# A change to a kernel

A Trainium2 kernel in raw Bass. Each change is traced through the code before it is run; then its result is given, and at the end why.

## The inputs

From the reference program:

~~~python
D_MODEL = 1024
BATCH = 1
SEQ = 2048
DEPTH = 2
DEC_BATCH = 8
DEC_SEQ = 8
PAST_LEN = 16384
PAGE_SIZE = 128
N_PAIRS = DEPTH // 2
GLA_HEADS = 4
GLA_DK = D_MODEL // 16
GLA_DV = D_MODEL // 8
GLA_RANK = 16
GLA_TAU = 16.0
RET_HEADS = 4
RET_DK = D_MODEL // 16
RET_DV = D_MODEL // 8
AB_CHUNK = 64
ROPE_BASE = 10000.0
GDN_HEADS = 8
GDN_DK = D_MODEL // 8
GDN_DV = D_MODEL // 8
CONV_W = 4
CONV_CH = GDN_HEADS * (2 * GDN_DK + GDN_DV)
GDN_CHUNK = 64
EPS = 1e-6
kernel_name = "hybrid_gla_retnet_gdn_adaln_step"
F32 = jnp.float32
_drawn_inputs = setup_inputs
def setup_inputs(seed: int = 0) -> dict:
    key = jax.random.key(seed)
    ks = jax.random.split(key, 24)
    nrm = jax.random.normal
    n_ab = 2 * GLA_HEADS * GLA_DK + 2 * GLA_HEADS * GLA_DV + GLA_RANK + 2 * RET_HEADS * RET_DK + 2 * RET_HEADS * RET_DV
    w_ab = GLA_HEADS * GLA_DV + RET_HEADS * RET_DV
    n_c = CONV_CH + GDN_HEADS * GDN_DV + 2 * GDN_HEADS
    w_c = GDN_HEADS * GDN_DV
    dt = jnp.exp(jax.random.uniform(ks[20], (N_PAIRS, GDN_HEADS), minval=np.log(1e-3), maxval=np.log(1e-1)))
    return {
        "x_prompt": nrm(ks[0], (BATCH, SEQ, D_MODEL), F32),
        "x_sample": nrm(ks[1], (DEC_BATCH, DEC_SEQ, D_MODEL), F32),
        "state_gla": 0.1 * nrm(ks[2], (N_PAIRS, DEC_BATCH, GLA_HEADS, GLA_DK, GLA_DV), F32),
        "state_ret": 0.1 * nrm(ks[3], (N_PAIRS, DEC_BATCH, RET_HEADS, RET_DK, RET_DV), F32),
        "state_delta": 0.1 * nrm(ks[4], (N_PAIRS, DEC_BATCH, GDN_HEADS, GDN_DK, GDN_DV), F32),
        "state_conv": nrm(ks[5], (N_PAIRS, DEC_BATCH, CONV_W - 1, CONV_CH), F32),
        "c_prompt": nrm(ks[6], (BATCH, D_MODEL), F32),
        "c_sample": nrm(ks[7], (DEC_BATCH, D_MODEL), F32),
        "w_ada": nrm(ks[8], (DEPTH, D_MODEL, 3 * D_MODEL), F32) * D_MODEL ** -0.5,
        "b_ada": 0.02 * nrm(ks[9], (DEPTH, 3 * D_MODEL), F32),
        "g_pre": 1.0 + 0.02 * nrm(ks[10], (DEPTH, D_MODEL), F32),
        "g_post": 1.0 + 0.02 * nrm(ks[11], (DEPTH, D_MODEL), F32),
        "w_in_ab": nrm(ks[12], (N_PAIRS, D_MODEL, n_ab), F32) * D_MODEL ** -0.5,
        "w_gla_gate_up": nrm(ks[13], (N_PAIRS, GLA_RANK, GLA_HEADS * GLA_DK), F32) * GLA_RANK ** -0.5,
        "b_gla_gate": 0.1 * nrm(ks[14], (N_PAIRS, GLA_HEADS * GLA_DK), F32),
        "g_norm_gla": 1.0 + 0.02 * nrm(ks[15], (N_PAIRS, GLA_DV), F32),
        "g_norm_ret": 1.0 + 0.02 * nrm(ks[16], (N_PAIRS, RET_DV), F32),
        "w_out_ab": nrm(ks[17], (N_PAIRS, w_ab, D_MODEL), F32) * w_ab ** -0.5,
        "w_in_c": nrm(ks[18], (N_PAIRS, D_MODEL, n_c), F32) * D_MODEL ** -0.5,
        "conv_c": nrm(ks[19], (N_PAIRS, CONV_W, CONV_CH), F32) * CONV_W ** -0.5,
        "a_log_c": jnp.log(jax.random.uniform(ks[21], (N_PAIRS, GDN_HEADS), minval=1.0, maxval=16.0)),
        "dt_bias_c": dt + jnp.log(-jnp.expm1(-dt)),
        "g_norm_c": 1.0 + 0.02 * nrm(ks[22], (N_PAIRS, GDN_DV), F32),
        "w_out_c": nrm(ks[23], (N_PAIRS, w_c, D_MODEL), F32) * w_c ** -0.5,
    }
def setup_inputs(seed=0):
    import zlib
    import numpy as np
    out = dict(_drawn_inputs(seed))
    spreads = {}
    factors = {'g_post': 3.959, 'g_norm_gla': 5.89, 'g_norm_ret': 5.768, 'g_norm_c': 7.105}
    for name, (base, spread) in spreads.items():
        noise = np.random.default_rng([zlib.crc32(name.encode()), seed]).standard_normal(out[name].shape)
        drawn = base * np.exp(spread * noise) if base else spread * noise
        out[name] = __import__('jax').numpy.asarray(drawn.astype(out[name].dtype))
    for name, factor in factors.items():
        out[name] = (out[name] * factor).astype(out[name].dtype)
    return out
~~~

## The kernel

This version passes the check below. Parts that the changes do not touch are left out, as marked.

~~~python
from contextlib import ExitStack
import numpy as np
import concourse.bass as bass
from concourse import mybir
F32 = mybir.dt.float32
BF16, F16 = mybir.dt.bfloat16, mybir.dt.float16
ALU = mybir.AluOpType
ACT = mybir.ActivationFunctionType
P = 128
D = 1024
KT = D // P
BLK = 512
TPB = BLK // P
NSEQ, LSEQ = 8, 8
NS = NSEQ * LSEQ
# ... lines 16 to 18 left out
DV = 128
DKA = 64
PAIRS = H // 2
TAU = 16.0
N_AB, N_C = 3088, 4112
CONV = 4
NCH = 24
HB = 64
# ... lines 27 to 33 stand in the diff
    f = np.float32
    t = {"ident": np.eye(P, dtype=f), "swap": np.eye(P, dtype=f)[i ^ 32]}
# ... lines 36 to 42 stand in the diff
    for s in (1, *LEVELS):
        t[f"pick{s}"] = -((half_c // s % 2 == 1) & (half_r // s == half_c // s - 1)).astype(f)
    t["reset"] = np.broadcast_to((np.arange(BLK) % P != 0).astype(f), (P, BLK))
    t["reset_s"] = np.broadcast_to((np.arange(NS) % LSEQ != 0).astype(f), (P, NS))
    t["seq"] = (r // LSEQ == np.arange(NSEQ)[None, :]).astype(f)
    sel = np.zeros((P, P), f)
    sel[[0, HB]] = 1
    t["sel"] = sel
    sel_s = np.zeros((P, NS), f)
    for e in range(2):
        sel_s[e * HB + 1 + np.arange(NS) // LSEQ, np.arange(NS)] = 1
    t["sel_s"] = sel_s
    lg = np.log1p(-(2.0 ** (-5.0 - np.arange(4))))
    head = np.stack([2 * g + i // DKA for g in range(2)], 1)
    l = lg[head]
    n = np.arange(P) + 1.0
    mid = P / 2
    dq = np.exp(l[:, :, None] * (n - mid)) * DKA ** -0.5
    dk = np.exp(-l[:, :, None] * (n - mid))
    t["dec"] = np.concatenate([dq, dk], 1).reshape(P, -1).astype(f)
    ns = np.arange(NS) % LSEQ + 1.0
    dq = np.exp(l[:, :, None] * ns) * DKA ** -0.5
    dk = np.exp(-l[:, :, None] * ns)
    t["dec_s"] = np.concatenate([dq, dk], 1).reshape(P, -1).astype(f)
    t["retd"] = np.exp(l * mid).astype(f)
    t["retd_s"] = np.exp(l * LSEQ).astype(f)
    inv = f(10000.0) ** (-(np.arange(32, dtype=f)) / f(32))
    pos = np.concatenate([np.arange(seq), PAST + np.arange(NS) % LSEQ]).astype(f)
    ang = (inv[i % 32][:, None] * pos[None, :]).astype(f)
    sign = np.where(i % 64 < 32, -1.0, 1.0)[:, None]
    rot = np.stack([np.cos(ang.astype(np.float64)), sign * np.sin(ang.astype(np.float64))], 1).astype(f)
    return {k: t[k] for k in TABLE_ORDER}, np.ascontiguousarray(rot)
TABLE = {}
# ... lines 76 to 119 left out
def load_tables(eng, sem, dst, names, table_d):
    at = 0
    for c0, w in runs(names):
        eng.dma_start(dst[:, at:at + w], table_d[:, c0:c0 + w]).then_inc(sem, 16)
        at += w
def runs(names):
    out = []
    for n in names:
        c0, w = TABLE[n]
        if out and sum(out[-1]) == c0:
            out[-1] = (out[-1][0], out[-1][1] + w)
        else:
            out.append((c0, w))
    return out
# ... lines 134 to 145 left out
class Cond:
# ... lines 147 to 165 left out
        src = self.io["w_ada"][self.layer].rearrange("(k p) n -> p k n", p=P)[:, :, n * 512:(n + 1) * 512]
# ... lines 167 to 170 left out
        src = self.io["w_ada"][self.layer].rearrange("(k p) n -> p k n", p=P)
# ... lines 172 to 186 left out
        before = [i for i in range(j) if self.psM[i] is self.psM[j]]
# ... lines 188 to 221 left out
    def take(self, act):
        act.wait_ge(self.modtr, 1)
        act.activation(self.modT[:, self.layer], self.psT[:, 0:16 * C9].rearrange("p (k c) -> p k c", c=C9), ACT.Copy
# ... lines 225 to 235 left out
    def gates(self, act, js=range(4)):
        for j in js:
            act.wait_ge(self.spread, j + 1)
            dst, rows = (self.gp, P) if j < 2 else (self.gs, NS)
            act.activation(dst[:, (j % 2) * 512:(j % 2 + 1) * 512], self.psG[j][0:rows, :], ACT.Copy).then_inc(self.gate_ready, 1)
# ... lines 241 to 245 left out
class Prep:
# ... lines 247 to 268 left out
    def load(self, sp, t, par, n):
        src = self.xp[bass.ts(t, P), :] if n == P else self.xs
# ... lines 271 to 309 left out
    def raw_low(self, act, t):
        act.wait_ge(self.tr, t + 1)
        dst = self.room[:, 0:4, t * P:(t + 1) * P]
        act.activation(dst, self.pst[0][:].rearrange("p (k n) -> p k n", n=P), ACT.Copy).then_inc(self.hf_a, 1)
    def raw_high(self, dve, t):
        dve.wait_ge(self.tr, t + 1)
        dst = self.room[:, 4:8, t * P:(t + 1) * P]
        dve.tensor_copy(dst, self.pst[1][:].rearrange("p (k n) -> p k n", n=P)).then_inc(self.hf_v, 1)
    def first_low(self, act, modT_ready, m_a, m_v, hi):
# ... lines 319 to 325 left out
        def upper(k):
            act.wait_ge(m_v if k % 2 else m_a, k // 2 + 1)
            act.activation(h[0][:, k, :], raw[:, k, :], ACT.Copy).then_inc(hi, 1)
# ... lines 329 to 393 left out
    def split_hi(self, act, t, low, col, n, room):
# ... lines 395 to 397 left out
        act.activation(room[0][:, :, col:col + n], self.hf[:, :, 0:n], ACT.Copy).then_inc(self.hi_done, 1)
# ... lines 399 to 402 left out
class Weights:
    def __init__(self, nc, ph, src, units, slots, stage=None, place=None):
        self.src, self.units, self.slots = src.rearrange("(k p) n -> p k n", p=P), units, slots
        if place is None:
            self.w = [ph.sb("w_hi", [P, KT, src.shape[1]], F16), ph.sb("w_lo", [P, KT, src.shape[1]], F16)]
        self.place = place or (lambda e, c0, m: self.w[e][:, :, c0:c0 + m])
# ... lines 409 to 411 left out
    def load(self, eng, u):
        if u < len(self.units):
            c0, m = self.units[u]
            wait(eng, self.lo_done, u - self.slots + 1)
            eng.dma_start(self.stage[u % self.slots][:, :, 0:m], self.src[:, :, c0:c0 + m]).then_inc(self.stage_in[u % self.slots], 16)
    def hi(self, act, u, load=True):
        if load:
            self.load(act, u + self.slots - 1)
        if u < len(self.units):
            c0, m = self.units[u]
            act.wait_ge(self.stage_in[u % self.slots], 16 * (u // self.slots + 1))
            act.activation(self.place(0, c0, m), self.stage[u % self.slots][:, :, 0:m], ACT.Copy).then_inc(self.hi_done, 1)
    def lo(self, eng, u):
        if u < len(self.units):
            c0, m = self.units[u]
            eng.wait_ge(self.hi_done, u + 1)
            eng.tensor_tensor(self.place(1, c0, m), self.stage[u % self.slots][:, :, 0:m], self.place(0, c0, m),
                              ALU.subtract).then_inc(self.lo_done, 1)
class RowWeights:
    def __init__(self, ph, src, keep, stage, free):
        self.src, self.stage, self.free = src, stage, free
# ... lines 433 to 442 left out
    def hi(self, act, u):
# ... lines 444 to 446 left out
        act.activation(self.w[0][:, self.at(u), :], self.stage[u % 2], ACT.Copy).then_inc(self.hi_done, 1)
# ... lines 448 to 450 left out
def halves(room):
    k = room.shape[1]
    flat = room[:].rearrange("p k n -> p (k n)")
    return [flat.bitcast(dt).rearrange("p (k e n) -> p k e n", e=2, k=k)[:, :, e] for e, dt in enumerate((BF16, F16))]
PASSES = ((0, 0), (0, 1), (1, 0))
def product(nc, dst, lhs, rhs, before=lambda k: None):
    for k in range(KT):
        before(k)
        for i, (a, b) in enumerate(PASSES):
            last = nc.tensor.matmul(dst, lhs(a, k), rhs(b, k), start=(k == 0 and i == 0), stop=(k == KT - 1 and i == len(PASSES) - 1))
    return last
def phase_in_ab(nc, io, modT, seq):
# ... lines 463 to 465 left out
    tab0 = io["raw"].enter_context(nc.sbuf_tensor("tab0", [P, width(first_names)], F32))
# ... lines 467 to 471 left out
    tv = {**table_views(tab0, first_names), **table_views(tab, names)}
# ... lines 473 to 490 left out
    RING, G = 4, 15 + 4 * TPB
    bank = ph.banks([f"b{i}" for i in range(RING)])
    pst = ph.banks(["t0", "t1"])
    psM = ph.banks(["m0", "m1"])
    tab_in, first_in, small_in, out = ph.sem("tab_in"), ph.sem("first_in"), ph.sem("small_in"), ph.sem("out")
    UNITS = [(1536, 16)] + [(c0 + i * P, P) for c0 in (0, 1552, 512, 2064, 1024, 2576) for i in range(4)]
# ... lines 497 to 500 left out
    def chan_at(c0):
        return c0 if c0 < 512 else (1024 if c0 == 1536 else 512 + c0 - 1552)
    def place(e, c0, m):
        for i, t0 in enumerate(TOKCOL):
            if t0 <= c0 < t0 + 512:
                return w_tok[e][:, i, :, c0 - t0:c0 - t0 + m]
        return w_chan[e][:, :, chan_at(c0):chan_at(c0) + m]
    weights = Weights(nc, ph, io["w_in_ab"], UNITS, 2, place=place)
    cs_in = ph.sem("cs_in")
    mm, evac = ph.sem("mm"), ph.sem("evac")
# ... lines 511 to 514 left out
    prep = Prep(nc, ph, 0, io["x_prompt"], io["x_sample"], modT, tv["ident"], nt, pst, io["keep32"], raw_next)
# ... lines 516 to 547 left out
    def _(sp):
# ... lines 549 to 572 left out
        def outputs(b, n, tiles, next_loads):
# ... lines 574 to 584 left out
            if n == BLK:
                sp.dma_start(io["dec0"][:, bass.ds(b * TPB, TPB), :], dec[:]).then_inc(out, 16)
# ... lines 587 to 595 left out
            if n == NS:
                for j in range(2):
                    sp.wait_ge(evac, RING + b * G + (12, 17)[j])
# ... lines 599 to 605 left out
            for j in range(4 * tiles):
                i, tc = divmod(j, tiles)
                sp.wait_ge(evac, RING + b * G + 15 + j + 1)
# ... lines 609 to 613 left out
        def rot_load(b, n):
            sp.wait_ge(r_done, b)
            sp.dma_start(cs[:, :, 0:n], io["rot"][:, :, bass.ds(b * BLK, n)]).then_inc(cs_in, 16)
# ... lines 617 to 624 left out
        sp.wait_ge(mm, G * nb)
# ... lines 626 to 665 left out
    def _(act):
# ... lines 667 to 669 left out
        act.activation(cT[:], bank[3][:, 0:KT * C9].rearrange("p (k c) -> p k c", c=C9), ACT.Copy).then_inc(cT_ready, 1)
# ... lines 671 to 685 left out
        act.sem_inc(evac, RING)
# ... lines 687 to 692 left out
        def groups(b, n, next_square, first=False, rows_at={}):
            chain.turn(2 * b)
            for q, g in enumerate(order(n)):
                src = bank[q % RING]
                act.wait_ge(mm, b * G + q + 1)
                if g == 0:
                    wait(act, centred, b)
                    wait(act, decays, b)
                    act.activation(glr[:, 0:n], src[0:16, 0:n], ACT.Copy).then_inc(evac, 1)
                elif g < 5:
                    if g == 1:
                        act.wait_ge(u_free, b + 1)
                    act.activation(u[:, g - 1, 0:n], src[:, 0:n], ACT.Copy).then_inc(evac, 1)
                elif g < 7:
                    act.activation(y[:, g - 5, 0:n], src[:, 0:n], ACT.Identity, bias=bgu[:, g - 5:g - 4]).then_inc(evac, 1)
                elif g < 11:
                    if g == 7:
                        act.wait_ge(r_free, b + 1)
                    act.activation(r[:, g - 7, 0:n], src[:, 0:n], ACT.Copy).then_inc(evac, 1)
                elif g < 15:
                    act.wait_ge(u_done, b + 1)
                    act.activation(rs[:, g - 11, 0:n], src[:, 0:n], ACT.Copy).then_inc(evac, 1)
                else:
                    j = g - 15
                    act.wait_ge(vz_out[j % 4], 16 * (b * TPB + j // 4 + 1))
                    act.activation(vz[:, j % 4, :], src[:], ACT.Copy if j < (2 * TPB if n == BLK else 1) else ACT.Silu).then_inc(evac, 1)
                if g == 6:
                    act.wait_ge(evac, RING + b * G + 7)
# ... lines 721 to 759 left out
    def _(dve):
# ... lines 761 to 773 left out
        dve.wait_ge(tab_in, 16 * len(runs(names)))
# ... lines 775 to 780 left out
        def work(b, n, next_tiles):
# ... lines 782 to 814 left out
            dve.wait_ge(evac, RING + b * G + (15 if n == BLK else 16))
# ... lines 816 to 825 left out
            else:
                dve.tensor_tensor(r[:, :, 0:n], r[:, :, 0:n], tv["dec_s"].rearrange("p (g n) -> p g n", n=NS), ALU.mult).then_inc(r_done, 1)
# ... lines 828 to 836 left out
    def _(pe):
        pe.wait_ge(first_in, 16 * len(runs(first_names)))
# ... lines 839 to 849 left out
        pe.wait_ge(tab_in, 16 * len(runs(names)))
        pe.wait_ge(small_in, 32)
        seen = set()
        def need(unit):
            if unit not in seen:
                seen.add(unit)
                pe.wait_ge(weights.lo_done, unit + 1)
# ... lines 857 to 859 left out
        def groups(b, n, next_tiles, first=False):
# ... lines 861 to 863 left out
            for q, g in enumerate(order(n)):
                dst = bank[q % RING]
                before = q if q >= RING else RING - G + max(j for j in range(G) if j % RING == q)
                pe.wait_ge(evac, b * G + before + 1)
                if g < 5 or 7 <= g < 11:
                    c0, m, unit = chan(g)
# ... lines 870 to 873 left out
                elif g < 7:
                    if g == 5:
                        pe.wait_ge(evac, RING + b * G + 1)
                    last = nc.tensor.matmul(dst[:, 0:n], wgu[:, (g - 5) * P:(g - 4) * P], glr[:, 0:n], start=True, stop=True)
                elif g < 15:
                    if g == 11:
                        pe.wait_ge(evac, RING + b * G + 11)
# ... lines 881 to 924 left out
        src = src_p[bass.ts(t, P), :] if n == P else src_s
# ... lines 926 to 928 left out
        dst = self.dst_p[bass.ts(t, P), :] if n == P else self.dst_s
# ... lines 930 to 1005 left out
class Early:
    def __init__(self, nc, ph, src, raw, x, xn, banks, mhalf, ident, modT, modT_ready):
        self.nc, self.src, self.raw, self.x, self.xn, self.banks = nc, src, raw, x, xn, banks
# ... lines 1009 to 1028 left out
    def norm(self, act, t):
        act.wait_ge(self.rsd, t + 1)
        act.activation(self.xn, self.x, ACT.Copy, scale=self.rs[:, t:t + 1]).then_inc(self.xnd, 1)
# ... lines 1032 to 1042 left out
    def scale_low(self, act):
# ... lines 1044 to 1050 left out
        for k in range(KT):
# ... lines 1052 to 1054 left out
            act.activation(self.h[0][:, k, :], self.tmp[k % 4], ACT.Copy).then_inc(self.hi, 1)
# ... lines 1056 to 1075 left out
def phase_mix_ab(nc, io, seq):
    stage_next = io["stage_next"] = io["keep"].enter_context(nc.sbuf_tensor("stage_next", [P, KT, 512], F32))
    ph = Phase(nc, "mixab")
    nt = seq // P
    names = ["incl", "incl_s", "seq", "eye_h"]
    tab = ph.sb("tab", [P, width(names)])
    tv = {**io["first_tables"], **table_views(tab, names)}
# ... lines 1083 to 1092 left out
    S = ph.sb("S", [P, PAIRS, DV])
# ... lines 1094 to 1104 left out
    tab_in, gate_in, gn_in, oT_hi = s("tab_in"), s("gate_in"), s("gn_in"), s("oT_hi")
# ... lines 1106 to 1127 left out
    cond = Cond(nc, ph, 1, io, io["modT"], [a[:] for a in ring], mod[:], gpre, gpost, qk[1][:].rearrange("p g n -> p (g n)"),
                z[1][0:NS].rearrange("p h d -> p (h d)"), cT, tv["ident"], tv["sel"], tv["sel_s"],
                (kv1, y0, y1), o_even, (o_odd, y0, y1, o_even))
    early = Early(nc, ph, io["x1"], io["raw_next"], v[1][:].rearrange("p h d -> p (h d)"), exn[:], sbank, fin.mhalf[:, 0:1],
                  tv["ident"], io["modT"][:, 1], cond.modT_ready)
# ... lines 1133 to 1142 left out
    def load_tile(sp, t, par, n):
        tok = bass.ts(t, P) if n == P else slice(seq, seq + NS)
# ... lines 1145 to 1147 left out
        if n == P:
            sp.dma_start(dec[par][:], io["dec0"][:, bass.ds(t, 1), :].rearrange("p o c -> p (o c)")).then_inc(tile_in[par], 16)
# ... lines 1150 to 1152 left out
    def _(sp):
        sp.sem_inc(tile_in[0], 64)
        load_tables(sp, tab_in, tab, names, io["table"])
# ... lines 1156 to 1192 left out
        for unit, stage in enumerate(stages):
# ... lines 1194 to 1236 left out
    def _(act):
        def ktok_copy(t, n):
            act.wait_ge(turned, t + 1)
            wait(act, kv_done, t)
            act.activation(ktok[0:n], kv0[0:n, :].rearrange("p (g c) -> p g c", g=PAIRS), ACT.Copy).then_inc(ktok_ready, 1)
        def oT_copy(t, n):
            act.wait_ge(o_turned, t + 1)
            wait(act, fin.yp, 2 * t)
            for i in range(2):
                last = act.activation(fin.oT_hi[:, 4 * i:4 * i + 4, 0:n], turned_o(i, n), ACT.Copy, scale=gn[:, i:i + 1])
# ... lines 1247 to 1291 left out
    def _(dve):
        dve.wait_ge(tab_in, 16 * len(runs(names)))
        dve.wait_ge(init, 1)
        chain = Steps(dve, dve_chain)
        def mask(t):
            dve.wait_ge(scored, t + 1)
            wait(dve, o_done, t)
            for e in range(2):
                b4 = sbank[e][:].rearrange("p (g c) -> p g c", g=PAIRS)
                for r0 in (0, DKA):
                    rows = slice(r0, r0 + DKA)
                    last = dve.tensor_tensor(sc[e][rows, :, r0:P], b4[rows, :, r0:P],
                                             bc(tv["incl"][rows, r0:P].unsqueeze(1), [DKA, PAIRS, P - r0]), ALU.mult)
# ... lines 1305 to 1368 left out
        def by_sequence(p):
            dve.tensor_tensor(vm[p % 2][:], bc(v[0][0:NS, 2 * p:2 * p + 2, :].rearrange("n h d -> n (h d)").unsqueeze(1), [NS, NSEQ, 2 * DV]),
                              bc(tv["seq"][0:NS, :].unsqueeze(2), [NS, NSEQ, 2 * DV]), ALU.mult).then_inc(vm_ready, 1)
# ... lines 1372 to 1376 left out
        for e in range(2):
            b4 = sbank[e][0:NS, 0:PAIRS * NS].rearrange("p (g c) -> p g c", g=PAIRS)
            last = dve.tensor_tensor(sc[e][0:NS, :, 0:NS], b4, bc(tv["incl_s"][0:NS, 0:NS].unsqueeze(1), [NS, PAIRS, NS]), ALU.mult)
# ... lines 1380 to 1385 left out
        src = lambda h: head(obank, h)[0:NS]
# ... lines 1387 to 1393 left out
        for p in range(PAIRS):
            dve.wait_ge(kv_done, nt + p + 1)
            for i, kv in enumerate((kv0, kv1)):
# ... lines 1397 to 1407 left out
        dve.tensor_copy(eye2.rearrange("p (e c) -> p e c", e=2), bc(tv["eye_h"].unsqueeze(1), [P, 2, HB])).then_inc(eye_ready, 1)
# ... lines 1409 to 1412 left out
    def _(pe):
        ident = tv["ident"]
# ... lines 1415 to 1493 left out
        dst = lambda e, p: obank[e][0:NS, p * P:(p + 1) * P]
# ... lines 1495 to 1512 left out
        for p in range(PAIRS):
# ... lines 1514 to 1516 left out
            for i, kv in enumerate((kv0, kv1)):
# ... lines 1518 to 1526 left out
        pe.wait_ge(cond.gate_ready, 4)
        fin.project_sample(pe, nt)
        pe.wait_ge(eye_ready, 1)
        fin.both_halves(pe, nt, eye2)
    ph.end()
def first_chunks(io):
    return io["raw_next"][:].rearrange("p k n -> p (k n)")[:, 0:NCH * P].rearrange("p (c n) -> p c n", c=NCH)
# ... lines 1534 to 1540 stand in the diff
    stages, rows = in_c_stages(io["stage_next"])
    weights = Weights(nc, ph, io["w_in_c"], UNITS, 2, stages)
    W = weights.w
    taps = ph.sb("taps", [P, NCH, CONV])
    ub = [ph.sb(f"ub{i}", [P, CONV - 1 + BLK]) for i in range(2)]
    acc = [ph.sb(f"acc{i}", [P, BLK]) for i in range(2)]
    so = [rows[:, i * BLK:(i + 1) * BLK] for i in range(2)]
    rows_s = weights.stage[0][:].rearrange("p k n -> p (k n)")
    zb = [io["stage_next"][:].rearrange("p k n -> p (k n)")[:, 3 * D + i * 512:3 * D + (i + 1) * 512] for i in range(2)]
    halo = ph.sb("halo", [P, NCH, CONV - 1])
    ab = ph.sb("ab", [P, nt + 1, 16])
# ... lines 1552 to 1555 left out
    RING = 4
    bank = ph.banks([f"b{i}" for i in range(RING)])
    pst = ph.banks(["t0", "t1"])
    ext = ph.banks(["e0", "e1"])
    thirds = (pst[0], pst[1], bank[RING - 1])
    s = ph.sem
    tab_in, rows_in, small_in, out, tail_out = s("tab_in"), s("rows_in"), s("small_in"), s("out"), s("tail_out")
    zero, mm, evac, conv_done, silu_done = s("zero"), s("mm"), s("evac"), s("conv_done"), s("silu_done")
    so_out = [s("so_out0"), s("so_out1")]
    z_out = [s("z_out0"), s("z_out1")]
    taps_turned, taps_ready, halo_turned, halo_ready = s("taps_turned"), s("taps_ready"), s("halo_turned"), s("halo_ready")
    tail_turned, tail_ready, cum, act_chain, dve_chain, col_ready = (s("tail_turned"), s("tail_ready"), s("cum"), s("act_chain"),
                                                                       s("dve_chain"), s("col_ready"))
    s_ab, s_mm, s_turned, s_z = s("s_ab"), s("s_mm"), s("s_turned"), s("s_z")
    ab_ready, ut_ready, us_ready, s_conv, s_silu, sz_ready, g_ready, s_out = (s(n) for n in (
        "ab_ready", "ut_ready", "us_ready", "s_conv", "s_silu", "sz_ready", "g_ready", "s_out"))
    beta_ready, sp_ready, b_exp, brow_ready = s("beta_ready"), s("sp_ready"), s("b_exp"), s("brow_ready")
    prep = Prep(nc, ph, 1, io["x1"], io["x1_s"], modT, tv["ident"], nt, pst, io["keep32"], io["raw_next"])
    h_sample = ph.sb("h_sample", [P, 2, KT * NS // 2])
# ... lines 1575 to 1581 stand in the diff
    TWICE = (3, 10)
    units_at = [range(AHEAD + g + sum(t < g for t in TWICE), AHEAD + g + 1 + sum(t <= g for t in TWICE)) for g in range(G)]
    hN_flat = prep.room_next[:].rearrange("p k n -> p (k n)")
    hf_flat = prep.hf[:].rearrange("p k n -> p (k n)")
    stage1 = weights.stage[1][:].rearrange("p k n -> p (k n)")
    tails = [prep.x[0][:, 0:512], prep.x[0][:, 512:D], prep.x[1][:, 0:512], prep.x[1][:, 512:D], acc[0][:], acc[1][:]]
    TAIL = (NCH + 3, NCH + 6, NCH + 9)
    ut = [ub[0][:, 0:512], ub[1][:, 0:512], hf_flat[:, 0:512]]
# ... lines 1590 to 1594 left out
    pair_bank = (ext[0], ext[1], bank[1])
    turn_bank = ((pst[0], pst[1]), (bank[3], bank[0]), (ext[0], ext[1]))
# ... lines 1597 to 1599 left out
    def _(sp):
        prep.first_tiles_done(sp)
        load_tables(sp, tab_in, tab, names, io["table"])
# ... lines 1603 to 1609 left out
        for i in range(2):
            sp.sem_inc(so_out[i], 16)
            sp.sem_inc(z_out[i], 16)
        def outputs(b, n, next_loads):
            for c in range(NCH):
                sp.wait_ge(silu_done, 2 + NCH * b + c + 1)
                sp.dma_start(io["qkv1"][c][:, bass.ds(b * BLK, n)], so[c % 2][:, 0:n]).then_inc(so_out[c % 2], 16)
                if c in TURN and TURN.index(c) < len(next_loads):
                    t, par, r = next_loads[TURN.index(c)]
                    if r:
                        sp.wait_ge(prep.xnd, t - 1)
# ... lines 1621 to 1627 stand in the diff
        b = nb - 2
        outputs(b, BLK, [(4 * b + 6 + tc, tc % 2, (P, P, NS, 0)[tc]) for tc in range(4)])
        sp.wait_ge(weights.lo_done, len(UNITS))
        for i in range(3):
            sp.dma_start(rows_s[32 * i:32 * i + 3 * NSEQ, :],
                         io["state_conv"].rearrange("s j c -> (s j) c")[:, i * D:(i + 1) * D]).then_inc(rows_in, 16)
        sp.wait_ge(mm, G * (nb - 1))
        for i in range(2):
            sp.wait_ge(so_out[i], 16 * (1 + NCH // 2))
# ... lines 1637 to 1641 left out
        for j in range(3):
            sp.wait_ge(ut_ready, j + 1)
            for half in range(2):
                c0 = (2 * j + half) * 512
                for l in range(LSEQ - 3, LSEQ):
                    sp.dma_start(io["conv_sample"][0][:, l - (LSEQ - 3), c0:c0 + 512],
                                 ut[j][half * NS + l:half * NS + NS:LSEQ, :]).then_inc(s_out, 16)
        sp.wait_ge(sz_ready, 1)
        for i in range(2):
            sp.dma_start(io["z1"][seq:seq + NS, i * 512:(i + 1) * 512], zb[0][i * NS:(i + 1) * NS, :]).then_inc(s_out, 16)
# ... lines 1652 to 1661 left out
        for i in range(2):
            sp.wait_ge(so_out[i], 16 * (1 + NCH // 2 * nb))
            sp.wait_ge(z_out[i], 16 * (nt + 1))
# ... lines 1665 to 1668 left out
    def _(pool):
        pool.memset(prep.mhalf[:], -0.5).then_inc(prep.half_set, 1)
        pool.memset(halo[:], 0.0)
        pool.memset(ab[:], 0.0).then_inc(zero, 1)
# ... lines 1673 to 1675 left out
        for g in range(G):
# ... lines 1677 to 1690 left out
    def _(act):
        weights.hi(act, 0, False)
        act.wait_ge(taps_turned, 1)
        for i in range(3):
            last = act.activation(taps[:, 8 * i:8 * i + 8, :], thirds[i][:, 0:8 * CONV].rearrange("p (c i) -> p c i", i=CONV), ACT.Copy)
        last.then_inc(taps_ready, 1)
        act.wait_ge(zero, 1)
        act.sem_inc(evac, RING)
        act.sem_inc(silu_done, 2)
        for u in range(1, AHEAD):
            weights.hi(act, u)
        def groups(b, next_square, first=False, final=False):
            def silu(c):
# ... lines 1704 to 1723 stand in the diff
                    for e in range(2):
                        act.activation(tails[2 * k + e][0:CONV - 1, :], ext[e][0:CONV - 1, :], ACT.Copy).then_inc(tail_ready, 1)
                if 1 <= g <= NCH:
                    silu(g - 1)
                for tc, (t, r_) in enumerate(next_square):
                    if g == SQUARE[tc]:
                        prep.square(act, t, tc % 2, 2 * (b + 1) + tc // 2, r_)
# ... lines 1731 to 1742 left out
        for i in range(3):
            last = act.activation(us[i][:, :, :, 0:CONV - 1], thirds[i][:, 0:192].rearrange("p (c s j) -> p c s j", c=8, s=NSEQ), ACT.Copy)
        last.then_inc(halo_ready, 1)
        act.wait_ge(s_ab, 1)
        act.activation(ab[0:NS, nt, :], bank[0][0:NS, 0:16], ACT.Copy).then_inc(ab_ready, 1)
        act.wait_ge(ab_ready, 1)
        act.activation(col[:, :, 0:H], ab[:, :, 0:H], ACT.Sigmoid).then_inc(beta_ready, 1)
# ... lines 1750 to 1758 left out
        def take(j):
            act.wait_ge(s_mm, j + 1)
            act.activation(ut[j], pair_bank[j][:], ACT.Copy).then_inc(ut_ready, 1)
        def place(j):
            act.wait_ge(s_turned, j + 1)
            for half in range(2):
                last = act.activation(us[j][:, 4 * half:4 * half + 4, :, CONV - 1:],
                                      turn_bank[j][half][:, 0:4 * NS].rearrange("p (c s l) -> p c s l", c=4, s=NSEQ), ACT.Copy)
# ... lines 1767 to 1776 left out
        act.wait_ge(z_out[0], 16 * (nt + 1))
        act.activation(zb[0][:], bank[2][:], ACT.Silu).then_inc(sz_ready, 1)
# ... lines 1779 to 1782 left out
    def _(dve):
# ... lines 1784 to 1787 left out
        LINKS = 5 * NCH
        def work(b, next_tiles):
            chain.turn(LINKS * b)
            for c in range(NCH):
                dve.wait_ge(evac, RING + b * G + c + 1)
# ... lines 1793 to 1795 left out
                dve.wait_ge(silu_done, NCH * b + c + 1)
# ... lines 1797 to 1801 left out
                for tc, (t, r_) in enumerate(next_tiles):
# ... lines 1803 to 1817 left out
        dve.tensor_tensor(tmp[0], ab[:, :, H:], bc(alog[:, 1:2, :], [P, nt + 1, H]), ALU.add).then_inc(sp_ready, 1)
# ... lines 1819 to 1846 left out
        dve.tensor_copy(brow_s, bank[0][0:H, 0:NS]).then_inc(brow_ready, 1)
# ... lines 1848 to 1851 left out
    def _(pe):
        ident = tv["ident"]
        pe.wait_ge(rows_in, 48)
        for c in range(NCH):
# ... lines 1856 to 1861 left out
        def need(unit):
            if unit not in seen:
                seen.add(unit)
                pe.wait_ge(weights.lo_done, unit + 1)
        def tail(k):
            pe.wait_ge(conv_done, 2 + NCH * nb)
            wait(pe, tail_ready, 2 * k)
            for c in range(8 * k, 8 * k + 8):
                last = nc.tensor.transpose(ext[c // 4 % 2][0:CONV - 1, (c % 4) * P:(c % 4 + 1) * P], halo[:, c, :], ident)
            last.then_inc(tail_turned, 1)
        def groups(b, next_tiles, final=False):
            if b:
                pe.wait_ge(prep.lo_done, TPB * (b + 1))
# ... lines 1875 to 1891 stand in the diff
                        prep.turn(pe, t, r_)
                if final and g in TAIL:
                    tail(TAIL.index(g))
        for b in range(nb - 1):
            groups(b, [(4 * b + 4 + tc, P) for tc in range(4)])
        groups(nb - 1, [(nt, NS)], final=True)
        pe.wait_ge(rows_in, 96)
        pe.wait_ge(prep.lo_done, nt + 1)
        pe.wait_ge(evac, RING + nb * G)
        for c in range(NCH):
# ... lines 1902 to 1906 left out
        product(nc, bank[0][0:NS, 0:16], h_s, lambda e, k: W[e][:, k, N_C - 16:N_C]).then_inc(s_ab, 1)
        def pair(dst, c0):
            for k in range(KT):
                for i, (a, b) in enumerate(PASSES):
                    for half in range(2):
                        last = nc.tensor.matmul(dst[half * NS:(half + 1) * NS, :], h_s(a, k),
                                                W[b][:, k, c0 + half * 512:c0 + (half + 1) * 512],
                                                start=(k == 0 and i == 0), stop=(k == KT - 1 and i == len(PASSES) - 1))
# ... lines 1915 to 1932 left out
        pair(bank[2], 3 * 1024).then_inc(s_z, 1)
        turned(2)
        pe.wait_ge(tab_in, 16 * len(runs(names)))
        pe.wait_ge(g_ready, 1)
        pe.wait_ge(us_ready, 2)
        nc.tensor.matmul(pst[0][:, 0:nt * H], tv["incl"], tmp[3][:, 0:nt, :], start=True, stop=True)
        nc.tensor.matmul(pst[0][0:NS, nt * H:(nt + 1) * H], tv["incl_s"][0:NS, 0:NS], tmp[3][0:NS, nt, :], start=False, stop=True,
                         skip_group_check=True).then_inc(cum, 1)
        nc.tensor.matmul(pst[1][0:nt * H, 0:P], prep.xn[:, 3 * NG:3 * NG + nt * H], tv["incl"], start=True, stop=True)
        nc.tensor.matmul(bank[0][0:H, 0:NS], tmp[3][0:NS, nt, :], tv["incl_s"][0:NS, 0:NS], start=True, stop=True).then_inc(cum, 1)
    ph.end()
    io["keep"].close()
def phase_mix_c(nc, io, seq):
    ph = Phase(nc, "mixc")
    nt = seq // P
    names = ["ident", "neg", "neg_s", "seq", "eye_h"] + [f"pick{w}" for w in (1, *LEVELS)]
    tab = ph.sb("tab", [P, width(names)])
    tv = table_views(tab, names)
    ident = io["first_tables"]["ident"]
    gn = ph.sb("gn", [P, 1])
    qkv = [first_chunks(io), ph.sb("qkv1", [P, NCH, P])]
    z = [io["raw_next"][:].rearrange("p k n -> p (k n)")[:, NCH * P:].rearrange("p (h d) -> p h d", h=H), ph.sb("z1", [P, H, DV])]
# ... lines 1955 to 1959 left out
    vtok, segw, BT, attn, N, X, vn, o1, o, S = mat.values()
# ... lines 1961 to 1963 left out
    lv = ph.sb("levels", [P, 2 * len(LEVELS), H, HB])
    BTm = {w: lv[:, 2 * i, :, :] for i, w in enumerate(reversed(LEVELS))}
    Y = {w: lv[:, 2 * i + 1, :, :] for i, w in enumerate(reversed(LEVELS))}
# ... lines 1967 to 1976 left out
    view = lambda bank: bank[:].rearrange("p (h c) -> p h c", h=4)
    A, B, C, yv = ([view(x) for x in pair] for pair in ((A0, A1), (B0, B1), (C0, C1), (y0, y1)))
    half_view = lambda bank: bank[:].rearrange("p (h c) -> p h c", h=H)
# ... lines 1980 to 1985 left out
    tab_in, gate_in, gn_in, oT_hi, init = s("tab_in"), s("gate_in"), s("gn_in"), s("oT_hi"), s("init")
# ... lines 1987 to 2005 left out
    NL = len(LEVELS)
# ... lines 2007 to 2014 left out
    def blocks(ap, w, odd):
        return ap.rearrange("p h (m e w) -> p h m e w", e=2, w=w)[:, :, :, odd, :]
# ... lines 2017 to 2019 left out
    W = NSEQ * P
    lv_flat, qkv_flat = lv[:].rearrange("p l h c -> p (l h c)"), qkv[1][:].rearrange("p c n -> p (c n)")
    SLOTS = 5
    room = [(lv_flat, 0), (lv_flat, W), (lv_flat, 2 * W), (qkv_flat, 0), (qkv_flat, W)]
    kq = [a[:, at:at + W].rearrange("p (s c) -> p s c", s=NSEQ) for a, at in room]
    kq_diag = [a[:, at:at + NSEQ * (P + LSEQ)].rearrange("p (s r) -> p s r", s=NSEQ) for a, at in room]
    kseq = [a[0:NS].rearrange("n (s d) -> n s d", s=NSEQ) for a in (
        *(m[:].rearrange("p h c -> p (h c)") for m in (seg[1], segw, BT, o1, ktok[1], z[1])), qkv_flat[:, 2 * W:], qkv_flat[:, 0:W])]
# ... lines 2028 to 2030 left out
    SHORT = LEVELS[:2]
    @block.sync
    def _(sp):
        def columns(t, n):
            return bass.ts(t, P) if n == P else slice(seq, seq + NS)
# ... lines 2036 to 2038 left out
        def load_rows(t, par, n):
            rows = io["brow"][bass.ts(t, H), :] if n == P else io["brow_s"]
# ... lines 2041 to 2046 left out
        first, last = TABLE[names[0]][0], sum(TABLE[names[-1]])
        sp.dma_start(tab[:], io["table"][:, first:last]).then_inc(tab_in, 16)
# ... lines 2049 to 2101 left out
    def _(pool):
# ... lines 2103 to 2107 left out
        pool.wait_ge(tab_in, 16)
# ... lines 2109 to 2137 left out
        def masked_levels(t, n, widths):
            pool.wait_ge(bt_ready, nth(t, 1))
            for w in widths:
                pool.tensor_tensor(BTm[w][0:n], BT[0:n, :, 0:HB], bc(tv[f"pick{w}"][0:n].unsqueeze(1), [n, H, HB]), ALU.mult
# ... lines 2142 to 2171 left out
        def keys_by_sequence(h):
# ... lines 2173 to 2176 left out
            pool.tensor_tensor(kseq[h], bc(ktok[0][0:NS, h:h + 1, :], [NS, NSEQ, P]), bc(tv["seq"][0:NS, :].unsqueeze(2), [NS, NSEQ, P]),
# ... lines 2178 to 2182 left out
        def body(t, par, base, next_half, x_half, n2=P):
            query_norms(t, P)
            early = t if isinstance(t, int) else 2
            decay_logs(t + 1, 1 - par, next_half, n2, tv["neg"] if n2 == P else tv["neg_s"])
# ... lines 2187 to 2192 left out
            if n2 != P:
                pool.wait_ge(tn_mm, nth(t, 1, NL, NL - 1))
                pool.memset(lv_flat[:, 0:3 * W], 0.0).then_inc(room_clear, 1)
            key_scales(t + 1, 1 - par, n2)
            if n2 != P:
                pool.wait_ge(r_mm, nth(t, 1))
                pool.memset(qkv_flat[:, 0:2 * W], 0.0).then_inc(room_clear, 1)
            decayed_values(t, par)
            masked_levels(t + 1, n2, LEVELS if n2 == P else LEVELS[:2])
            out_norms(t, P, base)
        decay_logs(0, 0, 0, P, tv["neg"])
        key_scales(0, 0, P)
        masked_levels(0, P, LEVELS)
# ... lines 2206 to 2225 left out
    def _(act):
        def weights_hi(units):
            for u in units:
                act.wait_ge(fin.weights.stage_in[u], 16)
                act.activation(fin.weights.w[0][:, :, u * P:(u + 1) * P], fin.weights.stage[u][:], ACT.Copy).then_inc(fin.weights.hi_done, 1)
# ... lines 2231 to 2247 left out
        def key_copy(t, par, n, g):
            act.activation(ktok[par][0:n, gs(g), :], B[g][0:n], ACT.Copy).then_inc(ktok_ready, 1)
# ... lines 2250 to 2256 left out
        def first_inverse(t, halves):
            for g in GRP:
                act.wait_ge(n0_ready, nth(t, g))
                for e in halves:
                    last = act.activation(N[HALF[e], gs(g), HALF[e]], N0[HALF[e], gs(g), :], ACT.Copy)
                last.then_inc(n0_copied, 1)
        def evacuate(t, k, g, halves, widths):
# ... lines 2264 to 2266 left out
            if not final or w == LEVELS[-1]:
                act.activation(blocks(T[HALF[0], gs(g), :], w, 0), blocks(LT[g][0][HALF[0]], w, 0), ACT.Copy).then_inc(t_lo, 1)
            if not final and g == 0 and 1 in halves:
                act.wait_ge(t_hi, nth(t, g, NL - 1, k))
            for e in halves if g == 0 else LOW:
                last = act.activation(blocks(N[HALF[e], gs(g), HALF[e]], w, 1), blocks(LN[g][e][HALF[e]], w, 1), ACT.Copy)
# ... lines 2273 to 2281 left out
        def across(t):
            act.wait_ge(y64_mm, t + 1)
            act.activation(Y64[HALF[1]], L64Y[HALF[1]], ACT.Copy, scale=-1.0).then_inc(y64_ready, 1)
        def first_outputs(t, n, par):
            for g in GRP:
                act.wait_ge(o1_mm, nth(t, g))
                for i, h in heads(g):
                    last = act.activation(o1[0:n, h, :], C[g][0:n, i, :], ACT.Copy, scale=col[par][0:n, 16 + h:17 + h])
                last.then_inc(o1_ready, 1)
        def new_values(t, n, par):
            act.wait_ge(wk_ready, t + 1)
            for g in GRP:
                act.wait_ge(v_mm, nth(t, g))
                for i, h in heads(g):
                    last = act.activation(vn[0:n, h, :], A[g][0:n, i, :], ACT.Copy, scale=wk[par][0:n, h:h + 1])
# ... lines 2297 to 2303 left out
        def oT_copy(t, n):
            for g in GRP:
                act.wait_ge(o_turned, nth(t, g))
                act.activation(fin.oT_hi[:, gs(g), 0:n], yv[g][:, :, 0:n], ACT.Copy, scale=gn[:, 0:1]).then_inc(oT_hi, 1)
        def body(t, par, next_half, n2=P):
# ... lines 2309 to 2318 left out
            levels(t, BOTH, LEVELS, beside)
# ... lines 2320 to 2350 left out
        def past_outputs(g):
            act.wait_ge(rt_mm, 4 * (g + 1))
            for i, h in heads(g):
                last = act.activation(vn[HB:HB + NS, h, :], R[g][HB:HB + NS, i, :], ACT.Copy, scale=col[0][HB:HB + NS, 16 + h:17 + h])
# ... lines 2355 to 2367 left out
    def _(dve):
        dve.wait_ge(tab_in, 16)
# ... lines 2370 to 2446 left out
        def output(t, n, bank):
            for g in GRP:
                dve.wait_ge(o2_mm, nth(t, g))
                dve.wait_ge(o1_ready, nth(t, g))
                dve.tensor_tensor(o[0:n, gs(g), :], bank[g][0:n], o1[0:n, gs(g), :], ALU.add).then_inc(o_ready, 1)
# ... lines 2452 to 2544 left out
        dve.tensor_copy(eye2, bc(tv["eye_h"].unsqueeze(1), [P, 2, HB])).then_inc(eye_ready, 1)
# ... lines 2546 to 2860 left out
~~~

## The check

Each version is built for the chip and then run in the instruction-level simulator with its race detector on. The run must end, and the outputs must be finite and agree with the reference within bounds. A version can fail by a data race, a semaphore race, a deadlock, NaN or inf, wrong values, a read of memory that it has not written, or a refusal by the build. The simulator fills memory that was never written with NaN and refuses most reads of bytes that still belong to an earlier tile.

## Change 1, to the kernel above

~~~diff
--- before.py
+++ after.py
@@ -27,7 +27,7 @@
 C9 = 1 + NSEQ
 LEVELS = (2, 4, 8, 16, 32)
 TABLE_ORDER = ("swap", "reset", "reset_s", "dec", "dec_s", "retd", "retd_s", "sel", "sel_s", "ident", "neg", "neg_s", "seq", "eye_h",
-               *(f"pick{w}" for w in (1, *LEVELS)), "incl", "incl_s")
+               *(f"pick{w}" for w in (1, *LEVELS)), "incl", "incl_s", "sel_ab")
 def tables(seq):
     i = np.arange(P)
     c, r = i[None, :], i[:, None]
@@ -36,7 +36,8 @@
     t["incl"] = (r <= c).astype(f)
     t["neg"] = np.where(r <= c, 0.0, -1e30).astype(f)
     same = (r // LSEQ == c // LSEQ) & (r < NS) & (c < NS)
-    t["incl_s"] = ((r <= c) & same).astype(f)
+    t["incl_s"] = ((r <= c) & same).astype(f)[:, 0:NS]
+    t["sel_ab"] = (np.arange(P)[:, None] % 32 == 16 + np.arange(16)[None, :]).astype(f)
     t["neg_s"] = np.where((r <= c) & same, 0.0, -1e30).astype(f)
     half_r, half_c = r % HB, np.arange(HB)[None, :]
     t["eye_h"] = (half_r == half_c).astype(f)
@@ -1534,7 +1535,7 @@
 def phase_in_c(nc, io, modT, seq):
     ph = Phase(nc, "inc")
     nb, nt = seq // BLK, seq // P
-    names = ["incl", "incl_s"]
+    names = ["incl", "incl_s", "sel_ab"]
     tab = ph.sb("tab", [P, width(names)])
     tv = {**io["first_tables"], **table_views(tab, names)}
     UNITS = [(i * P, min(P, N_C - i * P)) for i in range((N_C + P - 1) // P)]
@@ -1575,7 +1576,8 @@
     prep.rooms += [None] * (nb - 2) + [[h_sample[:, e, :].bitcast(dt).rearrange("p (k n) -> p k n", k=KT) for e, dt in enumerate((BF16, F16))]]
     pre_in = s("pre_in")
     block = ph.block()
-    G = NCH + 3 * TPB
+    ORDER = (*range(NCH + 2 * TPB - 1), NCH + 2 * TPB, NCH + 2 * TPB - 1, NCH + 2 * TPB + 1)
+    G = len(ORDER)
     TURN, SQUARE, LOW, HI = (5, 11, 17, 23), (1, 7, 13, 19), (6, 12, 18, 24), (9, 15, 21, 27)
     AHEAD = TPB
     NORM, HIGH = (2, 8, 14, 20), (6, 12, 18, 23)
@@ -1621,7 +1623,7 @@
                         prep.load(sp, t, par, r)
             for j in range(2 * TPB):
                 i, tc = divmod(j, TPB)
-                sp.wait_ge(evac, RING + b * G + NCH + j + 1)
+                sp.wait_ge(evac, RING + b * G + ORDER.index(NCH + j) + 1)
                 sp.dma_start(io["z1"][bass.ds(b * BLK + tc * P, P), i * 512:(i + 1) * 512], zb[j % 2][:]).then_inc(z_out[j % 2], 16)
         with sp.Fori(0, nb - 2) as b:
             outputs(b, BLK, [(4 * b + 6 + tc, tc % 2, P) for tc in range(4)])
@@ -1704,20 +1706,23 @@
                 act.wait_ge(conv_done, 2 + NCH * b + c + 1)
                 act.wait_ge(so_out[c % 2], 16 * (NCH // 2 * b + c // 2 + 1))
                 act.activation(so[c % 2], acc[c % 2][:], ACT.Silu).then_inc(silu_done, 1)
-            for g in range(G):
+            for g, label in enumerate(ORDER):
                 src = bank[g % RING]
                 act.wait_ge(mm, b * G + g + 1)
                 if g < NCH:
                     act.wait_ge(conv_done, NCH * b + g + 1)
                     act.activation(ub[g % 2][:, CONV - 1:], src[:], ACT.Copy).then_inc(evac, 1)
                 else:
-                    j = g - NCH
-                    i, tc = divmod(j, TPB)
-                    if i < 2:
+                    j = label - NCH
+                    if j < 2 * TPB:
                         act.wait_ge(z_out[j % 2], 16 * (TPB * b + j // 2 + 1))
                         act.activation(zb[j % 2][:], src[:], ACT.Silu).then_inc(evac, 1)
+                    elif j == 2 * TPB:
+                        act.wait_ge(z_out[0], 16 * (TPB * b + TPB + 1))
+                        act.activation(zb[0][:], src[:], ACT.Copy).then_inc(evac, 1)
                     else:
-                        act.activation(ab[:, bass.ds(b * TPB + tc, 1), :].rearrange("p o c -> p (o c)"), src[:, 0:16], ACT.Copy).then_inc(evac, 1)
+                        act.activation(ab[:, b * TPB:(b + 1) * TPB, :], src[:, 0:TPB * 16].rearrange("p (t c) -> p t c", c=16), ACT.Copy
+                                       ).then_inc(evac, 1)
                 if final and g in TAIL:
                     k = TAIL.index(g)
                     act.wait_ge(tail_turned, k + 1)
@@ -1875,17 +1880,30 @@
             else:
                 pe.wait_ge(prep.h_ready, 1)
             h = prep.at(b)
-            for g in range(G):
+            for g, label in enumerate(ORDER):
                 dst = bank[g % RING]
                 pe.wait_ge(evac, b * G + g + 1)
                 if g < NCH:
                     need(g)
                     last = product(nc, dst[:], lambda e, k: W[e][:, k, g * P:(g + 1) * P], lambda e, k: h[e][:, k, :])
+                elif label < NCH + 2 * TPB:
+                    i, tc = divmod(label - NCH, TPB)
+                    need((NCH + 3, NCH + 7)[i])
+                    c0 = NCH * P + i * 512
+                    last = product(nc, dst[:], lambda e, k: h[e][:, k, tc * P:(tc + 1) * P], lambda e, k: W[e][:, k, c0:c0 + 512])
+                elif label == NCH + 2 * TPB:
+                    need(NCH + 8)
+                    for step in range(2 * len(PASSES)):
+                        (x, y), odd = PASSES[step % len(PASSES)], step // len(PASSES)
+                        for quarter in range(4):
+                            k = 2 * quarter + odd
+                            last = nc.tensor.matmul(dst[quarter * 32:(quarter + 1) * 32, :], W[x][:, k, N_C - 32:N_C], h[y][:, k, :],
+                                                    start=step == 0, stop=step == 2 * len(PASSES) - 1)
                 else:
-                    i, tc = divmod(g - NCH, TPB)
-                    need((NCH + 3, NCH + 7, NCH + 8)[i])
-                    c0, m = NCH * P + i * 512, (512, 512, 16)[i]
-                    last = product(nc, dst[:, 0:m], lambda e, k: h[e][:, k, tc * P:(tc + 1) * P], lambda e, k: W[e][:, k, c0:c0 + m])
+                    pe.wait_ge(tab_in, 16 * len(runs(names)))
+                    pe.wait_ge(evac, RING + b * G + ORDER.index(NCH + 2 * TPB) + 1)
+                    for tc in range(TPB):
+                        last = nc.tensor.matmul(dst[:, tc * 16:(tc + 1) * 16], zb[0][:, tc * P:(tc + 1) * P], tv["sel_ab"], start=True, stop=True)
                 last.then_inc(mm, 1)
                 for tc, (t, r_) in enumerate(next_tiles):
                     if g == TURN[tc]:
~~~

### Trace

1. Hunks in order.
 - `TABLE_ORDER` gains `"sel_ab"` at its end.
 - `incl_s` is cut to `[:, 0:NS]` (128x64), and `sel_ab` (128x16) is built.
 - `phase_in_c`: `names` gains `sel_ab`, so `tab` becomes 128+64+16 columns.
 - `ORDER` replaces the plain count and `G = len(ORDER)`.
 - sync: the z1 store waits on `evac` through `ORDER.index`.
 - ACT: labels below 32 keep their branches; label 32 copies a bank to `zb[0]`; label 33 fills four tiles of `ab`, 16 columns each.
 - PE: label 32 is a 32-row product packed over four partition quadrants; label 33 is four fp32 matmuls of `zb[0]` with `sel_ab`. Banks are `bank[g % RING]`; semaphores are `evac`, `mm`, `tab_in`, `z_out[0]`.

2. Numbers. `NCH` = 24, `TPB` = 4, so `range(31)` gives labels 0..30, followed by 32, 31, 33. Position 31 holds label 32, position 32 holds label 31, position 33 holds label 33. `G` = 34; it was 24 + 12 = 36. `nb` = 2048/512 = 4 and `RING` = 4.

3. Tables. Does a user of `incl_s` need more than 64 columns? The printed uses slice `tv["incl_s"][0:NS, 0:NS]`, which is 64 wide. `tab` shrinks from 256 to 208 columns, so space is no concern. `incl`, `incl_s`, `sel_ab` stay adjacent at the end of the table, and PE waits `tab_in, 16 * len(runs(names))` before reading `sel_ab`. The mix_c span from `ident` through the last `pick` is ahead of the edit. This closes.

4. Packed product arithmetic. `W[x][:, k, N_C - 32:N_C]` takes columns 4080..4111; unit 31 covers 3968..4095 and unit 32 covers 4096..4111. `need(NCH + 8)` waits `lo_done` >= 33, which covers both. Each quarter sums k = 2·quarter and 2·quarter + 1 over three passes, six matmuls per quadrant. `start=step == 0` comes once per quadrant; the Trainium skill's PSUM page makes the cleared region one bank x the quadrants written, so the four groups do not clear each other. Rows 16..31 of each quadrant hold the wanted 16 columns, and `sel_ab` has ones where p % 32 == 16 + c, so the second matmul adds the four quarters. The output is [token, 16] per `tc`, which matches `src[:, 0:TPB * 16]` seen as (t c). The values agree with the old form.

5. `zb[0]` reuse. The even stores of block b are j = 0, 2, 4, 6, after a starting 16 on `z_out[0]`, so j = 6 brings it to 16·(4b + 5). ACT at label 32 waits `16 * (TPB * b + TPB + 1)`, the same number, so the store of j = 6 has read `zb[0]`. PE reads it after `evac` >= 4 + 34b + 32, which is the copy at position 31. The next writer is ACT at position 24 of block b+1, which waits `mm` >= 34(b+1) + 25; that count includes position 33 of block b. This closes with no race.

6. Sync waits. For j = 7, `ORDER.index(31) + 1` = 33, the count after position 32. For j = 6 it is 31. ACT at position 31 needs the store of j = 6, which needs only `evac` through position 30. PE at position 33 needs position 31 evacuated, and ACT at 31 needs only `mm` through 31. No cycle appears.

7. Other users of `G`. `units_at` at g = 33 starts at 4 + 33 + 2, past the 33 units; unit 32 falls at g = 26, before it is needed at position 31. `TAIL` = (27, 30, 33) still lies within 34 positions. `sp.wait_ge(mm, G * (nb - 1))` and `pe.wait_ge(evac, RING + nb * G)` follow the new `G`.

8. Bank ring across blocks. PE writes `dst = bank[g % RING]` after `pe.wait_ge(evac, b * G + g + 1)`; ACT starts `evac` at `RING`. Let N = b·G + g. The wait N + 1 means that N - 3 groups have been evacuated, so the group N - 4 is free. Inside one block, g - 4 is the same bank and the wait is exact: g = 5 waits 6, which is two evacuations, and frees g = 1. With the old `G` of 36, a multiple of 4, the rule also held across blocks. With 34 it is in question.

9. First trip of block 1. b = 1, g = 0 writes `bank[0]` after `evac` >= 35, which is 31 evacuations, positions 0..30 of block 0. The last user of `bank[0]` in block 0 is position 32 (32 % 4 = 0), label 31, whose evacuation raises `evac` to 37. The wait of 35 does not cover it. For g = 1, `bank[1]` was last used by position 33 (33 % 4 = 1), evacuated at 38, and the wait is 36. For g = 2 the wait is 37 and `bank[2]` was last used at position 30, evacuated at 35, so it is safe. For g = 3, `bank[3]` was last used at position 31 and the wait 38 covers it.

10. Does another wait order g = 0 of block 1 behind the Silu of position 32? PE at position 33 waits `evac` >= 4 + 32 = 36, position 31 only. After it PE meets `pe.wait_ge(prep.lo_done, TPB * (b + 1))`; the block's tile splits sit at positions named by `HI`, at most 27, so ACT issues its part of them ahead of position 32. The lines that raise `lo_done` are left out, but nothing printed ties it to the evacuation of position 32. `need(g)` is already satisfied for units in `seen`.

11. Timing of that pair. After the evacuation of position 31, ACT goes on to `act.activation(zb[j % 2][:], src[:], ACT.Silu)` reading `bank[0]`, once `z_out[1]` allows. PE, released by the same count, does four short matmuls into `bank[1]`, then starts the product of block 1 into all of `bank[0]`. The PSUM page states that TensorE writing while ScalarE reads one bank x quadrant raises `PSUM_COLLISION`. The write and read also touch the same bytes, and a z tile could be overwritten. The ab evacuation from `bank[1]` faces the same overlap with g = 1.

12. Contrast within the file: `phase_in_ab` computes `before = q if q >= RING else RING - G + max(...)` because its `G` of 31 is not a multiple of `RING`. `phase_in_c` has no such term, and ACT reads the same `g % RING`, so the two engines agree on the bank but not on when it is free. The same gap recurs entering blocks 2 and 3.

13. Weighing. The arithmetic, the table, `zb[0]` and the waits for stores close. The ring does not: `G` = 34 breaks the block-boundary reuse of banks 0 and 1, with the missing order present on every schedule. The forecast is a data race in PSUM between PE at block 1, position 0 and ACT at block 0, position 32; wrong z1 or ab values would be only the later consequence.

Verdict before the run: it fails with a data race (chance of passing: 4 in 100).

### Result

The version failed with a data race.

~~~text
PsumBankConflict: PSUM bank conflict (core 0): Activation READ(inc_b0) and the earlier PE WRITE(inc_b0) both use PSUM bank 0, partitions 0-31, and nothing orders them: the earlier instruction is PE instruction #5676 and engine Activation is only synchronized with PE instructions through #5659.
Prior Instruction I-10471 :  PE Matmult out=[dt.float32@inc_b0_set:[[512, 128], [1, 512]]] in=[dt.bfloat16@keep32_set+12288:[[16384, 128], [1, 512]], dt.float16@inc_w_hi_set+16448:[[32896, 128], [1, 128]]] start_tensor_calc=False stop_tensor_calc=False tile_size=(128, 128) tile_position=(0, 0) 
Current Instruction I-7732 : ACT Activation wait:S[inc_z_out1]>=64 out=[dt.float32@stage_next_set+3584:[[4096, 128], [1, 512]]] in=[dt.float32@inc_b0_set:[[512, 128], [1, 512]], 0, 1, 0] func=ActivationFunctionType.Silu  update:S[inc_evac]++1
~~~

## Trying a fix

Steps 8 to 11 found it. ACT's Silu read of `inc_b0`, waiting `inc_z_out1` >= 64, is position 32 of block 0. PE #5660 to #5663 are position 33, so #5676 is block 1's thirteenth matmul. The wait must name each bank's last user.

~~~diff
--- before.py
+++ after.py
@@ -1883,5 +1883,6 @@
             for g, label in enumerate(ORDER):
                 dst = bank[g % RING]
-                pe.wait_ge(evac, b * G + g + 1)
+                before = g if g >= RING else RING - G + max(j for j in range(G) if j % RING == g)
+                pe.wait_ge(evac, b * G + before + 1)
                 if g < NCH:
                     need(g)
~~~

At block 1 the first four waits become 37, 38, 35 and 36, exactly the evacuations of positions 32, 33, 30 and 31; later blocks shift by 34. Block 0 waits for at most 4, which `act.sem_inc(evac, RING)` supplies. ACT's positions 32 and 33 need only PE work already issued, so no deadlock appears. The remaining risk is a left-out line that still assumes the old `G`, or a fault in the ab path that this race hid. Chance of passing: 87 in 100.

The patched version passed the check.

The run confirms that the patched waits clear the bank race and show neither a deadlock nor another fault in the ab path; the patched version was not run on a chip. The patch cures the fault: each of the first four positions of a block now names its bank's last user, and the change stays whole. PE now starts block 1 only after the Silu of position 32, as the shared `bank[0]` requires. No other printed place needs mending.

## Why change 1 failed

A wait counted over the whole run frees the group four back in that count. It fits `bank[g % RING]`, which restarts in every block, only while `G` is a multiple of `RING`; `G = NCH + 3 * TPB` = 36 protected these lines.

A chip could be harmed too, which was not run: the Trainium skill's PSUM page says a TensorE write at the same time as a ScalarE read on one bank and quadrant raises `PSUM_COLLISION`, and the colliding read mostly gets wrong data.

The trace in hindsight. The forecast was right. Steps 8 and 9 decided it. Step 10 rested partly on left-out lines, those that raise `lo_done`; the message settles its doubt, since nothing orders the two.

Step 12 holds: in `phase_in_ab` `G` is `15 + 4 * TPB`, which is 31, no multiple of 4, and the patched version takes over that phase's `before` term. Step 11's second overlap, the `ab` copy from `bank[1]` against position 1 (wait 36, evacuation at 38), is likely but not named by the message; the patched version waits for 38 there too.

To carry over. When a change alters the number of groups per block, check that a ring index restarting each block still agrees with a wait counted over the whole run: either the count stays a multiple of the ring size, or the wait at a block's start names the last user of each bank, or both engines index by the running count.
